# A change to a kernel

A Trainium2 kernel in raw Bass. Each change is traced through the code before it is run; then its result is given, and at the end why.

## The inputs

From the reference program:

~~~python
D_MODEL = 2048
BATCH = 1
SEQ = 256
DEPTH = 2
GRID_W = 64
CTX_LEN = 256
HEAD_DIM = 128
N_Q_HEADS = 8
N_KV_HEADS = 2
Q_PER_KV = N_Q_HEADS // N_KV_HEADS
ATTN_W = N_Q_HEADS * HEAD_DIM
KV_W = N_KV_HEADS * HEAD_DIM
Q_BLOCK = 128
ATTN_SCALE = HEAD_DIM ** -0.5
ROPE_THETA = 10000.0
AXIS_DIM = HEAD_DIM // 2
N_FREQ = AXIS_DIM // 2
CONV_CH = 1024
CONV_WIDTH = 31
CHUNK = 128
SGU_W = D_MODEL
SGU_GROUPS = 8
SGU_GW = SGU_W // SGU_GROUPS
EV_SPLITS = [KV_W, 2 * KV_W, 2 * KV_W + ATTN_W, 2 * KV_W + 2 * ATTN_W,
             2 * KV_W + 2 * ATTN_W + 2 * CONV_CH]
EV_IN = 2 * KV_W + 2 * ATTN_W + 3 * CONV_CH
EV_MIX = ATTN_W + CONV_CH
OD_IN = 3 * SGU_W
N_EVEN = (DEPTH + 1) // 2
N_ODD = DEPTH // 2
EPS = 1e-6
_first_inputs = first_inputs
_narrow_inputs = first_inputs
DEPTH_2 = 1
ATTN_HEADS = 8
ATTN_HEAD_DIM = 128
ATTN_WIDTH = ATTN_HEADS * ATTN_HEAD_DIM
SSM_WIDTH = D_MODEL // 4
SSM_GROUP = 16
SSM_GROUPS = SSM_WIDTH // SSM_GROUP
SSM_STATE = 64
DT_MIN = 1e-3
def setup_inputs(seed=0):
    out = dict(first_inputs(seed))
    for name, value in second_inputs(seed + 1).items():
        if name != "x":
            out[name + "_2"] = value
    return out
def setup_inputs(seed=0):
    import zlib
    import numpy as np
    out = dict(_drawn_inputs(seed))
    spreads = {}
    factors = {'b_ada_2': 8.0,
     'norm1_w_2': 8.0,
     'b_forget_2': 8.0,
     'q_norm_w_2': 8.0,
     'k_norm_w_2': 8.0,
     'ssm_A_re_2': 64.0,
     'ssm_A_im_2': 64.0,
     'ssm_log_dt_2': 64.0,
     'ssm_B_re_2': 64.0,
     'ssm_B_im_2': 64.0,
     'ssm_C_re_2': 64.0,
     'ssm_C_im_2': 64.0,
     'ssm_D_2': 8.0,
     'w_glu_2': 8.0,
     'b_glu_2': 8.0,
     'w_ssm_up_2': 3.148,
     'norm2_w_2': 8.0,
     'w_peer_q_2': 4.836,
     'peer_sub_keys_2': 4.858,
     'peer_u_2': 5.439,
     'peer_v_2': 4.847}
    for name, (base, spread) in spreads.items():
        noise = np.random.default_rng([zlib.crc32(name.encode()), seed]).standard_normal(out[name].shape)
        drawn = base * np.exp(spread * noise) if base else spread * noise
        out[name] = __import__('jax').numpy.asarray(drawn.astype(out[name].dtype))
    for name, factor in factors.items():
        out[name] = (out[name] * factor).astype(out[name].dtype)
    return out
~~~

## The kernel

This version passes the check below. Parts that the changes do not touch are left out, as marked.

~~~python
from contextlib import ExitStack
import concourse.bass as bass
from concourse import mybir
from concourse.alu_op_type import AluOpType as ALU
import numpy as np
F32 = mybir.dt.float32
U32 = mybir.dt.uint32
ACT = mybir.ActivationFunctionType
AX = mybir.AxisListType.X
P = 128
TOK = 256
D = 2048
DT = D // P
EPS = 1e-6
CHUNK = 2048
SLOTS = 4
HEADS = 8
HD = 128
# ... lines 19 to 21 left out
PADW = TOK + CONV_W - 1
SEL = 16
NSLOT = HEADS * SEL
# ... lines 25 to 35 left out
CHUNK0, UNIT0 = {}, {}
# ... lines 37 to 47 left out
PRE_GROUPS = 2
ADA = ["gate0", "shift1", "scale1", "gate1", "shift2", "scale2", "gate2", "shift3", "scale3", "gate3"]
NADA = 16 * (PRE_GROUPS + len(ADA))
MOD = {"shift0": 0, "scale0": 1, "shift0c": 2, "scale0c": 3}
MOD.update({n: 4 + i for i, n in enumerate(ADA)})
# ... lines 53 to 59 stand in the diff
VEC = {}
_at = 0
for _n, _w in (("cond", 48), ("ada_b", 192), ("norm_g0", 16), ("norm_g1", 16), ("final_g", 16), ("norm1_w", 16),
               ("norm2_w", 16), ("q_norm", 1), ("k_norm", 1), ("q_norm_2", 1), ("k_norm_2", 1),
# ... lines 64 to 69 left out
def constants():
    t = np.zeros((P, NCONST), np.float32)
    def put(name, a):
        a0, w = CONST[name]
        t[:, a0:a0 + w] = a
# ... lines 75 to 88 left out
    qpos = np.arange(2)[None, :, None] * P + np.arange(P)[:, None, None]
    put("mask", np.where(np.arange(TOK)[None, None, :] <= qpos, 0.0, NEG).reshape(P, -1))
    g = np.zeros((P, 4, 8))
    for p in range(P):
        for j in range(4):
# ... lines 94 to 99 stand in the diff
        def sb(name, shape, dt=F32):
            return ctx.enter_context(nc.sbuf_tensor(name, shape, dt))
        def sem(name):
            return ctx.enter_context(nc.semaphore(name))
        x = sb("x", [P, DT, TOK])
        h = sb("h", [P, DT, TOK])
        ring = sb("ring", [P, SLOTS, CHUNK])
        aring = sb("aring", [P, SLOTS, CHUNK])
        proj = sb("proj", [P, 48, TOK])
        acc = sb("acc", [P, 2, CHUNK])
        sq = sb("sq", [P, DT * TOK])
        att = sb("att", [P, CONV_T * PADW])
        cst = sb("cst", [P, NCONST])
        vec = sb("vec", [P, NVEC])
        mods = sb("mods", [P, 14 * 16])
        gs = sb("gs", [P, 16])
        cond = sb("cond", [P, 48])
# ... lines 117 to 122 stand in the diff
        G = [ctx.enter_context(nc.psum_tensor(f"G{i}", [P, 512], F32)) for i in range(2)]
        B6 = ctx.enter_context(nc.psum_tensor("B6", [P, 512], F32))
        B7 = ctx.enter_context(nc.psum_tensor("B7", [P, 512], F32))
        O = [B6, B7]
        def C(name):
            a, w = CONST[name]
            return cst[:, a:a + w]
        def V(name):
            a, w = VEC[name]
            return vec[:, a:a + w]
        def mod(name):
            return mods[:, 16 * MOD[name]:16 * MOD[name] + 16]
        def flat(ap):
            return ap.rearrange("p a b -> p (a b)")
# ... lines 137 to 140 left out
        ident, ones = C("ident"), C("ones")
# ... lines 142 to 145 left out
        head_sq_at = sq[:, 2048:4096]
        eps = small[:, 8:9]
# ... lines 148 to 152 left out
        consts_in, vecs_in, x_in, ctx_in = sem("consts_in"), sem("vecs_in"), sem("x_in"), sem("ctx_in")
        spatial_in, bs_in, keys_in, g3b_in = sem("spatial_in"), sem("bs_in"), sem("keys_in"), sem("g3b_in")
        w_in = [sem(f"w_in{s}") for s in range(SLOTS)]
        ada_in = [sem(f"ada_in{s}") for s in range(SLOTS)]
        unit_done, unit_evac = sem("unit_done"), sem("unit_evac")
        ada_pe_used, ada_dve_used = sem("ada_pe_used"), sem("ada_dve_used")
        cond_ready, pre_rows, pre_cols = sem("cond_ready"), sem("pre_rows"), sem("pre_cols")
        mod_sums, mod_copied, mods_ready = sem("mod_sums"), sem("mod_copied"), sem("mods_ready")
        dve_step = sem("dve_step")
# ... lines 162 to 167 stand in the diff
        pt_done, pt_copied, pv_done, o_read = sem("pt_done"), sem("pt_copied"), sem("pv_done"), sem("o_read")
        conv_normed, conv_act, mix_ready = sem("conv_normed"), sem("conv_act"), sem("mix_ready")
        gate_v_ready, vt_done, vt_copied = sem("gate_v_ready"), sem("vt_done"), sem("vt_copied")
        sgu_done, sgu_read, sgu_ready = sem("sgu_done"), sem("sgu_read"), sem("sgu_ready")
        f_done, f_exp_in, f_exp, f_ln_in, f_ln, cum_ready = (sem("f_done"), sem("f_exp_in"), sem("f_exp"),
                                                             sem("f_ln_in"), sem("f_ln"), sem("cum_ready"))
        trig_in, trig_out = sem("trig_in"), sem("trig_out")
        ssm_bc, ssm_bt, ssm_btc = sem("ssm_bc"), sem("ssm_bt"), sem("ssm_btc")
        ssm_bu, ssm_s, ssm_y, ssm_yd, ssm_g = (sem("ssm_bu"), sem("ssm_s"), sem("ssm_y"), sem("ssm_yd"), sem("ssm_g"))
        glu_ready, merged = sem("glu_ready"), sem("merged")
        g3_done, g3_ready = sem("g3_done"), sem("g3_ready")
        sc_done, sc_copied = sem("sc_done"), sem("sc_copied")
        ht_done, ht_copied = sem("ht_done"), sem("ht_copied")
        gexp_in, gexp_out, picks_ready = sem("gexp_in"), sem("gexp_out"), sem("picks_ready")
        u_in = [sem(f"u_in{s}") for s in range(SLOTS)]
        v_in = [sem(f"v_in{s}") for s in range(SLOTS)]
        gathers_begun = sem("gathers_begun")
        idx_set, dot_done, gelu_done, coef_ready, v_added = (sem("idx_set"), sem("dot_done"), sem("gelu_done"),
                                                             sem("coef_ready"), sem("v_added"))
        tile_step, conv_step, x_normed = sem("tile_step"), sem("conv_step"), sem("x_normed")
        out_ready, stored = sem("out_ready"), sem("stored")
        block = ctx.enter_context(nc.Block())
        @block.sync
        def _(sp):
            sp.dma_start(vec[:, :], vecs).then_inc(vecs_in, 16)
            sp.dma_start(flat(x[:, :, :]), xT).then_inc(x_in, 16)
            sp.dma_start(flat(craw), ctxT).then_inc(ctx_in, 16)
# ... lines 195 to 212 left out
            for tt in range(2):
                sp.wait_ge(out_ready, tt + 1)
                sp.dma_start(out[tt * P:(tt + 1) * P, :], flat(h[:, :, :])[:, tt * D:(tt + 1) * D]).then_inc(stored, 16)
            sp.wait_ge(stored, 32)
        @block.gpsimd
        def _(pool):
            def load(a, slot):
                pool.dma_start(aring[:, slot, :], ada[a]).then_inc(ada_in[slot], 16)
# ... lines 221 to 226 left out
            for s in range(SLOTS):
                pool.wait_ge(ada_pe_used, 16 * PRE_GROUPS - SLOTS + s + 1)
                load(16 * PRE_GROUPS + s, s)
            with pool.Fori(1, 16 * len(ADA) // SLOTS) as i:
                for s in range(SLOTS):
                    pool.wait_ge(ada_dve_used, SLOTS * i + s - SLOTS + 1)
# ... lines 233 to 236 left out
            pool.wait_ge(picks_ready, 1)
            pool.wait_ge(unit_done, NUNIT)
            pool.wait_ge(ada_dve_used, 16 * len(ADA))
            picks = flat(proj[:, 38:39, :]).bitcast(U32)
            def gather(n, s, before):
                if before is not None:
                    pool.wait_ge(dot_done, before)
                    pool.wait_ge(v_added, before)
                nc.gpsimd.tensor_copy(idx[:, s:s + 1], picks[:, bass.ds(n, 1)]).then_inc(idx_set, 1)
# ... lines 246 to 249 left out
                pool.indirect_dma_start(aring[:, s, :], None, peer_v, where).then_inc(v_in[s], 16)
# ... lines 251 to 255 left out
            pool.wait_ge(picks_ready, 2)
# ... lines 257 to 260 left out
        def _(pe):
# ... lines 262 to 269 left out
            def dense(name, rhss, k=DT, first=0, count=None, fresh=None):
                per = len(rhss)
                n = dict((a, b) for a, b, _ in STREAM)[name]
                count = n if count is None else count
                c0, u0 = CHUNK0[name] + first, UNIT0[name] + first * per
                def chunk(j, i):
                    c = c0 + j
                    pe.wait_ge(w_in[c % SLOTS], 16 * (c // SLOTS + 1) + 16 * i)
                    for e in range(per):
                        u = u0 + j * per + e
                        if u >= 2:
                            pe.wait_ge(unit_evac, u - 1 + i * SLOTS * per)
                        if name == "kv" and j == 0 and e == 1:
                            pe.wait_ge(hc_ready, 1)
                        unit(c % SLOTS, e * k * P if per * k == DT else 0, k, rhss[e], u, unit_bank(u),
                             fresh if j == 0 and e == 0 else None)
                whole = count // SLOTS
                if whole >= 2 and u0 >= 2 and (SLOTS * per) % 2 == 0:
                    with pe.Fori(0, whole) as i:
                        for j in range(SLOTS):
                            chunk(j, i)
                    for j in range(whole * SLOTS, count):
                        chunk(j, 0)
                else:
                    for j in range(count):
                        chunk(j, 0)
            sums = [0]
            def feature_sum(src, n, at_a_time=None, bank=B7):
                for t in range(n):
                    if t % (at_a_time or n) == 0:
                        sums[0] += 1
                        pe.wait_ge(sum_in, sums[0])
# ... lines 302 to 315 stand in the diff
                pe.wait_ge(rot_in, rots[0])
                for j, s in enumerate(srcs):
                    w = s.shape[-1]
                    mm = nc.tensor.matmul(M[:, j * w:(j + 1) * w], lhsT=C("rot"), rhs=s, start=True, stop=True)
                mm.then_inc(rot_done, 1)
            def mod_sum(g, units):
                pe.wait_ge(ada_dve_used, 16 * (g + 1))
                pe.wait_ge(unit_evac, units)
                for m in range(DT):
                    mm = nc.tensor.matmul(G[0][:, m:m + 1], lhsT=acc[:, g % 2, m * P:(m + 1) * P],
                                          rhs=ones[:, 0:1], start=True, stop=True)
                mm.then_inc(mod_sums, 1)
                pe.wait_ge(mod_copied, g + 1)
# ... lines 329 to 365 left out
            for g in range(PRE_GROUPS):
                if g > 0:
                    pe.wait_ge(pre_rows, g)
                for t in range(DT):
                    pe.wait_ge(ada_in[t % SLOTS], 16 * (4 * g + t // SLOTS + 1))
# ... lines 371 to 380 left out
                for m in range(DT):
                    mm = nc.tensor.matmul(B6[:, g * 32 + 2 * m:g * 32 + 2 * m + 2], lhsT=acc[0:2, g, m * P:(m + 1) * P],
                                          rhs=ident[0:2, 0:2], start=True, stop=True)
                mm.then_inc(pre_cols, 1)
# ... lines 385 to 400 stand in the diff
                    mm = nc.tensor.transpose(M[:, 1024 + kt * 256 + g * P:1024 + kt * 256 + (g + 1) * P],
                                             kv_vals[:, g, kt * P:(kt + 1) * P], ident)
            mm.then_inc(v_turned, 1)
            pe.wait_ge(v_ready, 1)
            vtok = sq[:, 3072:4096]
            def zb(first, count=1):
                dense("ev", [h], first=32 + first, count=count)
            def conv_mean():
                pe.wait_ge(unit_evac, UNIT0["ev"] + 34)
# ... lines 410 to 413 left out
            def conv_variance():
                pe.wait_ge(unit_evac, UNIT0["ev"] + 36)
# ... lines 416 to 419 left out
            attention(0, 4, lambda hh: proj[:, hh, :], lambda hh: kv_keys[:, hh // 4, :],
                      lambda hh, kt: vtok[:, kt * 256 + (hh // 4) * P:kt * 256 + (hh // 4 + 1) * P],
                      sq[:, 2048:3072], False,
                      {0: lambda: zb(0, 2), 1: conv_mean, 2: lambda: zb(2), 3: zb_after_mean, 4: conv_variance,
# ... lines 424 to 429 stand in the diff
            dense("od", [h], first=4, count=12)
            pe.wait_ge(unit_evac, UNIT0["od"] + 16)
            for t in range(DT):
                mm = nc.tensor.matmul(B7[:, 0:TOK], lhsT=ones, rhs=proj[:, t, :], start=(t == 0), stop=(t == DT - 1))
# ... lines 434 to 499 left out
            dense("w_in", [h], first=8, count=4)
            for q in range(1, 4):
                outputs_of_states(q - 1)
                turn_b(q)
                inputs_of_states(q)
# ... lines 505 to 514 stand in the diff
                    mm = nc.tensor.transpose(M[:, kt * 1024 + hh * P:kt * 1024 + (hh + 1) * P],
                                             proj[:, 20 + hh, kt * P:(kt + 1) * P], ident)
            mm.then_inc(v_turned, 1)
# ... lines 518 to 537 left out
            pe.wait_ge(ada_dve_used, 16 * len(ADA))
# ... lines 539 to 543 left out
            def turn_to_tokens(src, first):
                for b in range(4):
                    half = (b % 2) * 1024
                    if first + b >= 2:
                        pe.wait_ge(ht_copied, first + b - 1)
# ... lines 549 to 572 left out
        def _(act):
            def leave(u, dst, func, i=0, per=0, scale=1.0, bias=0.0):
                act.wait_ge(unit_done, u + 1 + i)
                nc.scalar.activation(dst, G[u % 2][:, 0:TOK], func, bias=bias, scale=scale).then_inc(unit_evac, 1)
# ... lines 577 to 587 left out
            def mod_out(g):
                act.wait_ge(mod_sums, g + 1)
                nc.scalar.activation(mods[:, 16 * (4 + g):16 * (5 + g)], G[0][:, 0:16], ACT.Copy).then_inc(mod_copied, 1)
            sums = [0]
            def std(n, count=1, bank=B7):
                sums[0] += count
                act.wait_ge(sum_done, sums[0])
                nc.scalar.activation(rstd[:, :], bank[:, 0:TOK], ACT.Sqrt, bias=eps, scale=1.0 / n).then_inc(std_ready, 1)
            def modulate(nth, shift):
                for t in range(DT):
                    act.wait_ge(h_scaled, 4 * nth + t // 4 + 1)
# ... lines 599 to 608 stand in the diff
                    act.wait_ge(nmax_ready, base + hh + 1)
                    if base == 0 and hh > 0:
                        act.wait_ge(pt_done, base + hh)
                    for qt in range(2):
                        src = M[:, qt * w:(qt + 1) * w] if nk == 4 else att[:, qt * w:(qt + 1) * w]
                        nc.scalar.activation(att[:, qt * w:(qt + 1) * w], src, ACT.Exp, bias=small[:, 2 + qt:3 + qt],
                                                 scale=scale, accum_out=small[:, 4 + qt:5 + qt]).then_inc(exp_done, 1)
                exps(0)
                for hh in range(HEADS):
# ... lines 618 to 620 left out
                    nc.scalar.activation(pt, M[:, 1024:1024 + nk * 256], ACT.Copy).then_inc(pt_copied, 1)
# ... lines 622 to 627 left out
            nc.scalar.activation(cond[:, :], V("cond"), ACT.Silu).then_inc(cond_ready, 1)
            act.wait_ge(trig_in, 1)
            nc.scalar.activation(small[:, 64:96], small[:, 64:96], ACT.Sin).then_inc(trig_out, 1)
            for g in range(PRE_GROUPS):
                act.wait_ge(ada_pe_used, 16 * (g + 1))
                nc.scalar.activation(acc[0:2, g, :], M[0:2, :], ACT.Copy).then_inc(pre_rows, 1)
# ... lines 634 to 637 left out
            for t in range(4):
                dst = (kv_keys if t < 2 else kv_vals)[:, t % 2, :]
                leave(2 * t, dst[:, 0:TOK], ACT.Copy)
# ... lines 641 to 654 stand in the diff
                act.wait_ge(conv_normed, 1)
                for t in range(CONV_T):
                    nc.scalar.activation(proj[:, 8 + t, :], proj[:, 8 + t, :], ACT.Silu, bias=V("ln_b")[:, t:t + 1],
                                         scale=V("ln_g")[:, t:t + 1]).then_inc(conv_act, 1)
            def zb(first, count=1):
# ... lines 660 to 663 left out
            softmax_steps(0, 4, sq[:, 2048:3072], HD ** -0.5,
                          {0: lambda: zb(0, 2), 2: lambda: zb(2), 3: lambda: zb(3),
                           4: lambda: std(CONV_T * P, count=2, bank=G[1]), 5: lambda: zb(4), 6: zb_and_conv,
                           7: lambda: zb(6, 2)})
            act.dma_start(att[:, 0:1024], wsT).then_inc(spatial_in, 16)
# ... lines 669 to 674 stand in the diff
            u = UNIT0["od"]
            leave_many(u, 0, 16, ACT.Gelu_apprx_tanh)
            mod_out(3)
            leave_many(u + 16, 16, 16, ACT.Gelu_apprx_tanh)
            std(D, count=2)
            mod_out(4)
            leave_many(u + 32, 32, 16, ACT.Silu)
            for b in range(4):
                act.wait_ge(vt_done, b + 1)
                half = (b % 2) * 1024
                nc.scalar.activation(sq[:, (b // 2) * D + (b % 2) * 1024:(b // 2) * D + (b % 2) * 1024 + 1024],
                                     M[:, half:half + 1024], ACT.Copy).then_inc(vt_copied, 1)
# ... lines 687 to 699 left out
            def copy_b(q):
                act.wait_ge(ssm_bt, q + 1)
                nc.scalar.activation(sq[:, 0:1024].rearrange("p (a b) -> p a b", a=2),
                                     M[:, :].rearrange("p (a b) -> p a b", a=2)[:, :, 0:512], ACT.Copy).then_inc(ssm_btc, 1)
            def gelu_y(q):
                act.wait_ge(ssm_yd, q + 1)
                nc.scalar.activation(proj[:, q, :], proj[:, q, :], ACT.Gelu).then_inc(ssm_g, 1)
            copy_b(0)
            leave_many(u + 4, 4, 4, ACT.Copy)
            leave_many(u + 8, 8, 4, ACT.Copy)
            for q in range(1, 4):
                copy_b(q)
                leave_many(u + 8 + 4 * q, 8 + 4 * q, 4, ACT.Copy)
# ... lines 713 to 720 stand in the diff
            nc.scalar.activation(flat(proj[:, 36:44, :]), M[:, :], ACT.Copy).then_inc(v_ready, 1)
            def ssm_up(first):
                for n in range(4 * first, 4 * first + 4):
                    leave(UNIT0["ssm_up"] + n, sq[:, n * TOK:(n + 1) * TOK] if n < 8 else proj[:, 20 + n, :], ACT.Copy)
            softmax_steps(8, 2, sq[:, 2048:2560], 1.0,
# ... lines 726 to 738 left out
            act.dma_start(flat(proj[:, 40:48, :]), keysT).then_inc(keys_in, 16)
# ... lines 740 to 742 left out
            def keep_scores(r):
                act.wait_ge(sc_done, r + 1)
                nc.scalar.activation(scores[:, r, :], O[r % 2][:, 0:TOK], ACT.Copy).then_inc(sc_copied, 1)
# ... lines 746 to 750 left out
            def to_tokens(dst, first):
                for b in range(4):
                    act.wait_ge(ht_done, first + b + 1)
                    half = (b % 2) * 1024
                    nc.scalar.activation(dst[:, (b // 2) * D + half:(b // 2) * D + half + 1024], M[:, half:half + 1024],
# ... lines 756 to 774 stand in the diff
            counts = {}
            def step(ins, on=None):
                s, key = (dve_step, "step") if on is None else (on, on.name)
                counts[key] = counts.get(key, 0) + 1
                ins.then_inc(s, 1)
                dve.wait_ge(s, counts[key])
# ... lines 781 to 806 left out
            def ada_group(g):
                if g < 2:
                    dve.wait_ge(pre_cols, 2)
                else:
                    dve.wait_ge(mod_sums, g - 1)
                v = 0 if g < 4 else 32
                a = acc[:, g % 2, :]
                def chunk(k, i):
                    s = k % SLOTS
                    dve.wait_ge(ada_in[s], 16 * (4 * (PRE_GROUPS + g) + 1 + i))
                    c = cond[:, bass.ds(v + s + SLOTS * i, 1)]
                    if k == 0 and isinstance(i, int):
                        V_.tensor_scalar(a, aring[:, s, :], c, None, ALU.mult).then_inc(ada_dve_used, 1)
                    else:
                        dve.wait_ge(ada_dve_used, 16 * g + s + SLOTS * i)
                        V_.scalar_tensor_tensor(out=a, in0=aring[:, s, :], scalar=c, in1=a, op0=ALU.mult,
                                                op1=ALU.add).then_inc(ada_dve_used, 1)
                for k in range(SLOTS):
                    chunk(k, 0)
# ... lines 826 to 843 stand in the diff
                t = tiles(head_sq_at[:, 0:n * TOK], n)
                step(tt(t, tiles(M[:, 0:n * TOK], n), over_tiles(C("sin"), n), ALU.mult))
                step(tt(src3, src3, over_tiles(C("cos"), n), ALU.mult))
                return tt(src3, src3, t, ALU.add)
            def softmax(base, nk, scale, finish, between={}):
                w = nk * P
                probs = att[:, 0:2 * w].rearrange("p (a b) -> p a b", a=2)
                def maxima(hh):
                    dve.wait_ge(s_done, base + hh + 1)
                    s = M[:, 0:2 * w].rearrange("p (a b) -> p a b", a=2)
                    if base:
                        if hh:
                            dve.wait_ge(pt_done, base + hh)
                        step(tt(probs, s, C("mask").rearrange("p (a b) -> p a b", a=2), ALU.add))
                        s = probs
                    step(V_.tensor_reduce(small[:, 0:2], s, AX, ALU.max))
                    step(V_.tensor_scalar(small[:, 2:4], small[:, 0:2], -scale, None, ALU.mult), on=nmax_ready)
                maxima(0)
                for hh in range(HEADS):
                    dve.wait_ge(exp_done, 2 * (base + hh + 1))
                    step(V_.reciprocal(small[:, 6:8], small[:, 4:6]))
                    step(V_.tensor_scalar(probs[:, 0, :], probs[:, 0, :], small[:, 6:7], None, ALU.mult))
                    step(V_.tensor_scalar(probs[:, 1, :], probs[:, 1, :], small[:, 7:8], None, ALU.mult), on=p_ready)
                    if hh + 1 < HEADS:
                        maxima(hh + 1)
                    dve.wait_ge(pv_done, base + hh + 1)
                    finish(hh, O[hh % 2][:, 0:TOK])
                    if hh in between:
                        between[hh]()
# ... lines 873 to 950 left out
            for v in range(2):
                step(tt(mods[:, 32 * v:32 * v + 32].rearrange("p (g m) -> p g m", g=2),
                        B6[:, 0:64].rearrange("p (g m v) -> p v g m", g=2, v=2)[:, v],
                        V("ada_b")[:, 0:32].rearrange("p (g m) -> p g m", g=2), ALU.add))
            norm_weight(gs[:, :], V("norm_g0"), mod("scale0"))
            dve.sem_inc(h_scaled, 4)
            norm_weight(S(176), V("norm_g0"), mod("scale0c"))
            affine(flat(hc), DT, S(176), mod("shift0c"))
# ... lines 959 to 966 stand in the diff
            padded = tiles(att[:, :], CONV_T)
            step(tt(padded[:, :, CONV_W // 2:CONV_W // 2 + TOK], proj[:, 8:16, :], proj[:, 16:24, :], ALU.mult))
            aflat, pflat = att[:, :], flat(proj[:, :, :])
            def conv_pairs(first, count):
                with dve.Fori(first, first + count) as i:
                    for k in range(CONV_W):
                        for e in range(2):
                            o = pflat[:, bass.ds((8 + e) * TOK + i * (2 * TOK), TOK)]
                            src = aflat[:, bass.ds(e * PADW + k + i * (2 * PADW), TOK)]
# ... lines 976 to 979 left out
                            else:
                                dve.wait_ge(conv_step, 2 * (k - 1) + e + 1 + i * (2 * CONV_W))
                                V_.scalar_tensor_tensor(out=o, in0=src, scalar=wk, in1=o, op0=ALU.mult,
# ... lines 983 to 994 stand in the diff
            conv = proj[:, 8:16, :]
            dve.sem_inc(sum_in, 1)
            counts[sum_in.name] += 1
            def conv_centre():
                centre(conv, CONV_T, 3, bank=G[1])
                square_sum(conv, CONV_T, dst=flat(proj[:, 16:24, :]))
# ... lines 1001 to 1007 stand in the diff
            dve.wait_ge(unit_evac, ev + 40)
            step(tt(conv[:, 6:8, :], conv[:, 6:8, :], proj[:, 38:40, :], ALU.mult), on=mix_ready)
            def square_four(j):
                step(tt(sq[:, 1024 * j:1024 * (j + 1)], flat(x[:, 4 * j:4 * j + 4, :]), flat(x[:, 4 * j:4 * j + 4, :]),
# ... lines 1012 to 1018 left out
            def normed_into_h(norm, scale):
                norm_weight(gs[:, :], norm, scale)
                root()
                for j in range(4):
                    four = slice(4 * j, 4 * j + 4)
                    step(tt(h[:, four, :], x[:, four, :], over_tiles(rstd[:, :], 4), ALU.mult), on=h_scaled)
# ... lines 1025 to 1030 stand in the diff
            od = UNIT0["od"]
            v = proj[:, 0:16, :]
            centre(v, DT, 6)
# ... lines 1034 to 1041 left out
            dve.wait_ge(unit_evac, od + 48)
# ... lines 1043 to 1045 left out
            for b in range(4):
                dve.wait_ge(sgu_done, b + 1)
                for e in range(2):
                    g = 2 * b + e
                    lo = (b % 2) * 1024 + e * 512
                    step(tt(tiles(flat(proj[:, 2 * g:2 * g + 2, :]), 4), tiles(M[:, lo:lo + 512], 4),
                            over_tiles(att[:, 1024 + g * P:1024 + (g + 1) * P], 4), ALU.add),
                         on=sgu_read if e else None)
# ... lines 1054 to 1068 left out
            gmask = C("gmask").rearrange("p (j g) -> p j g", j=4).unsqueeze(3).to_broadcast([P, 4, 8, 16])
            def expand(dst, name, q, on=None):
                src = square(V(name))[:, 4 * q:4 * q + 4, :].unsqueeze(2).to_broadcast([P, 4, 8, 16])
# ... lines 1072 to 1093 left out
            def ssm(q):
# ... lines 1095 to 1122 left out
                cross(w_im, zr, turn_sin, zi, turn_cos, ALU.add, on=ssm_s)
                dve.wait_ge(ssm_y, q + 1)
                step(V_.scalar_tensor_tensor(out=proj[:, q, :], in0=proj[:, q, :], scalar=V("ssm_D")[:, q:q + 1],
                                             in1=B6[:, 0:TOK], op0=ALU.mult, op1=ALU.add), on=ssm_yd)
# ... lines 1127 to 1136 stand in the diff
            def keep_attention(hh, o):
                step(V_.tensor_copy(proj[:, 12 + hh, :], o), on=o_read)
            softmax(8, 2, 1.0, keep_attention)
            ada_group(7)
# ... lines 1141 to 1172 left out
            iota = C("iota").unsqueeze(1).to_broadcast([P, 16, 16])
# ... lines 1174 to 1179 left out
            def pick_experts(tk, hh):
                here = slice(hh * SEL, (hh + 1) * SEL)
                pair = flat(proj[:, 16 + 2 * hh + tk:17 + 2 * hh + tk, :])
                pair3 = pair.rearrange("p (a b) -> p a b", a=16)
                step(tt(pair3, sv[tk][:, 2 * hh, :].unsqueeze(2).to_broadcast([P, 16, 16]),
                        sv[tk][:, 2 * hh + 1, :].unsqueeze(1).to_broadcast([P, 16, 16]), ALU.add))
                top16(pair, tv[tk][:, hh, :], tp[tk][:, here], 256)
                step(V_.tensor_copy(small[:, 16:48], si[tk][:, 2 * hh * SEL:(2 * hh + 2) * SEL]))
                step(V_.tensor_scalar(half_i[:, 0:16], tp[tk][:, here], 4, None, ALU.logical_shift_right))
                step(V_.tensor_scalar(half_i[:, 16:32], tp[tk][:, here], 15, None, ALU.bitwise_and))
                step(V_.tensor_copy(half_f, half_i))
                for s in range(2):
                    step(tt(pair3, half_f[:, s * 16:(s + 1) * 16].unsqueeze(2).to_broadcast([P, 16, 16]), iota,
                            ALU.is_equal))
                    step(tt(pair3, pair3, sif[:, s, :].unsqueeze(1).to_broadcast([P, 16, 16]), ALU.mult))
                    step(V_.tensor_reduce(chosen[:, s * 128 + hh * SEL:s * 128 + (hh + 1) * SEL], pair3, AX, ALU.add))
                step(V_.scalar_tensor_tensor(out=chosen[:, here], in0=chosen[:, here], scalar=128.0,
                                             in1=chosen[:, 128 + hh * SEL:128 + (hh + 1) * SEL], op0=ALU.mult, op1=ALU.add))
                at = tk * P + hh * SEL
                step(V_.tensor_copy(tile(38).bitcast(U32)[:, at:at + SEL], chosen[:, here]))
            def top_keys(tk, r):
                top16(proj[:, 16 + r, tk * P:(tk + 1) * P], sv[tk][:, r, :], si[tk][:, r * SEL:(r + 1) * SEL], P)
            def weigh_picks(tk):
                gw = tile(39)[:, tk * P:(tk + 1) * P]
                gw3 = gw.rearrange("p (h k) -> p h k", h=8)
                step(tt(gw3, tv[tk], tv[tk][:, :, 0:1].to_broadcast([P, 8, 16]), ALU.subtract), on=gexp_in)
                dve.wait_ge(gexp_out, tk + 1)
                step(V_.tensor_reduce(gsum[:, 0:8], gw3, AX, ALU.add))
                step(V_.reciprocal(gsum[:, 8:16], gsum[:, 0:8]))
                step(tt(gw3, gw3, gsum[:, 8:16].unsqueeze(2).to_broadcast([P, 8, 16]), ALU.mult), on=picks_ready)
            for hh in range(HEADS):
                dve.wait_ge(sc_copied, 2 * hh + 1)
# ... lines 1212 to 1226 stand in the diff
            dve.wait_ge(sc_done, 16)
            unused = flat(proj[:, 0:8, :])
            for tk in range(2):
                total = flat(h[:, :, :])[:, tk * D:(tk + 1) * D]
                tokens = sq[:, tk * D:(tk + 1) * D]
                def dot(i, s):
                    n = NSLOT * tk + s
                    dve.wait_ge(u_in[s], 16 * (NSLOT // SLOTS * tk + 1) + 16 * i)
                    if not (tk == 0 and s == 0):
                        dve.wait_ge(dot_done, n + SLOTS * i)
                    V_.tensor_tensor_reduce(out=unused, in0=tokens, in1=ring[:, s, :], scale=1.0, scalar=0.0,
                                            op0=ALU.mult, op1=ALU.add, accum_out=dots[:, s:s + 1]).then_inc(dot_done, 1)
                def add(i, s):
                    n = NSLOT * tk + s
                    dve.wait_ge(v_in[s], 16 * (NSLOT // SLOTS * tk + 1) + 16 * i)
                    dve.wait_ge(coef_ready, n + 1 + SLOTS * i)
                    if not (tk == 0 and s == 0):
# ... lines 1244 to 1255 stand in the diff
                step(tt(total, total, acc[:, tk, :], ALU.add), on=out_ready)
def kernel(**inputs):
    import concourse.bacc as bacc
# ... lines 1259 to 1269 left out
    ev = a["ev_w_in"][0]
# ... lines 1271 to 1282 left out
    def put(name, v):
        at, w = VEC[name]
        vecs[:, at:at + w] = v
# ... lines 1286 to 1316 left out
~~~

## The check

Each version is built for the chip and then run in the instruction-level simulator with its race detector on. The run must end, and the outputs must be finite and agree with the reference within bounds. A version can fail by a data race, a semaphore race, a deadlock, NaN or inf, wrong values, a read of memory that it has not written, or a refusal by the build. The simulator fills memory that was never written with NaN and refuses most reads of bytes that still belong to an earlier tile.

## Change 1, to the kernel above

~~~diff
--- before.py
+++ after.py
@@ -53,7 +53,7 @@
 CONST = {}
 _at = 0
 for _n, _w in (("ident", 128), ("ones", 128), ("rot", 128), ("cos", TOK), ("sin", TOK), ("mask", 2 * TOK),
-               ("gmask", 32), ("iota", 16)):
+               ("gmask", 32), ("iota", 16), ("head_col", 2 * HEADS - 1)):
     CONST[_n] = (_at, _w)
     _at += _w
 NCONST = _at
@@ -94,6 +94,7 @@
             g[p, j, 2 * j + p // 64] = 1.0
     put("gmask", g.reshape(P, 32))
     put("iota", np.arange(16.0)[None, :])
+    put("head_col", np.arange(2 * HEADS - 1)[None, :] == HEADS - 1)
     return t
 def build(nc, xT, ctxT, consts, vecs, weights, ada, keysT, wsT, bs, g3_bias, peer_u, peer_v, out):
     with ExitStack() as ctx:
@@ -117,6 +118,7 @@
         rstd = sb("rstd", [P, TOK])
         small = sb("small", [P, 192])
         powers = sb("powers", [P, 8, 2, 16])
+        head_rows = sb("head_rows", [HEADS, 2, TOK])
         idx = sb("idx", [P, SLOTS], U32)
         dots = sb("dots", [P, 3 * SLOTS])
         M = ctx.enter_context(nc.psum_tensor("M", [P, 2048], F32))
@@ -162,6 +164,7 @@
         sum_in, sum_done, std_ready = sem("sum_in"), sem("sum_done"), sem("std_ready")
         h_scaled, h_ready, hc_ready = sem("h_scaled"), sem("h_ready"), sem("hc_ready")
         head_sq, head_sums, head_std = sem("head_sq"), sem("head_sums"), sem("head_std")
+        head_inv, head_spread, head_used = sem("head_inv"), sem("head_spread"), sem("head_used")
         rot_in, rot_done, qk_ready = sem("rot_in"), sem("rot_done"), sem("qk_ready")
         v_turned, v_ready = sem("v_turned"), sem("v_ready")
         s_done, nmax_ready, exp_done, p_ready = sem("s_done"), sem("nmax_ready"), sem("exp_done"), sem("p_ready")
@@ -302,14 +305,23 @@
                     mm = nc.tensor.matmul(bank[:, 0:TOK], lhsT=ones, rhs=src[:, t * TOK:(t + 1) * TOK],
                                           start=(t == 0), stop=(t == n - 1))
                 mm.then_inc(sum_done, 1)
-            heads_n = [0]
-            def head_sum(n):
+            heads_n = [0, 0]
+            def head_sum(n, squares=head_sq_at, row=0):
                 heads_n[0] += 1
                 pe.wait_ge(head_sq, heads_n[0])
-                for j in range(n // 2):
-                    mm = nc.tensor.matmul(M[:, j * 512:(j + 1) * 512], lhsT=ones, rhs=head_sq_at[:, j * 512:(j + 1) * 512],
-                                          start=True, stop=True)
+                for j in range(n):
+                    mm = nc.tensor.matmul((B6 if row else M)[0:HEADS, 0:TOK],
+                                          lhsT=C("head_col")[:, HEADS - 1 - j:2 * HEADS - 1 - j],
+                                          rhs=squares[:, j * TOK:(j + 1) * TOK], start=(j == 0), stop=(j == n - 1))
                 mm.then_inc(head_sums, 1)
+            def head_rows_spread(n, row=0):
+                heads_n[1] += 1
+                pe.wait_ge(head_inv, heads_n[1])
+                for j in range(n):
+                    mm = nc.tensor.matmul(M[:, j * TOK:(j + 1) * TOK],
+                                          lhsT=ident[0:HEADS, j:j + 1].to_broadcast([HEADS, P]),
+                                          rhs=head_rows[:, row, :], start=True, stop=True)
+                mm.then_inc(head_spread, 1)
             rots = [0]
             def rotate(srcs):
                 rots[0] += 1
@@ -385,16 +397,19 @@
             dense("kv", [h, hc], fresh=0)
             dense("ev", [h], first=0, count=8)
             head_sum(4)
-            dense("ev", [h], first=8, count=8)
+            dense("ev", [h], first=8, count=2)
+            head_rows_spread(4)
+            dense("ev", [h], first=10, count=6)
             rotate([kv_keys[:, g, 0:TOK] for g in range(2)])
             dense("ev", [h], first=16, count=8)
             dense("ev", [h], first=24, count=2)
             head_sum(8)
-            dense("ev", [h], first=26, count=2)
+            dense("ev", [h], first=26, count=1)
+            head_rows_spread(8)
+            dense("ev", [h], first=27, count=1)
             rotate([flat(proj[:, 0:8, :])[:, j * 512:(j + 1) * 512] for j in range(4)])
             dense("ev", [h], first=28, count=4)
             mod_sum(0, UNIT0["ev"] + 32)
-            mod_sum(1, UNIT0["ev"] + 32)
             pe.wait_ge(qk_ready, 1)
             for g in range(KV):
                 for kt in range(4):
@@ -424,6 +439,7 @@
                        5: lambda: zb(4), 6: zb_after_variance, 7: lambda: zb(6, 2)})
             pe.wait_ge(mix_ready, 1)
             dense("ev_out", [proj])
+            mod_sum(1, UNIT0["od"])
             mod_sum(2, UNIT0["od"])
             feature_sum(sq, DT, 4)
             dense("od", [h], first=0, count=4, fresh=1)
@@ -505,10 +521,13 @@
                 dense("w_in", [h], first=8 + 4 * q, count=4)
             outputs_of_states(3)
             dense("w_in", [h], first=24, count=4)
-            head_sum(8)
-            head_sum(8)
+            head_sum(8, sq, row=0)
+            head_sum(8, row=1)
+            head_rows_spread(8, row=0)
             pe.wait_ge(ssm_g, 4)
             dense("glu", [proj, proj, proj, proj], k=4)
+            pe.wait_ge(head_used, 1)
+            head_rows_spread(8, row=1)
             pe.wait_ge(qk_ready, 2)
             for hh in range(HEADS):
                 for kt in range(2):
@@ -599,10 +618,11 @@
                     nc.scalar.activation(h[:, t, :], h[:, t, :], ACT.Identity, bias=shift[:, t:t + 1],
                                          scale=gs[:, t:t + 1]).then_inc(h_ready, 1)
             hn = [0]
-            def head_stds(n):
+            def head_stds(row=0):
                 hn[0] += 1
                 act.wait_ge(head_sums, hn[0])
-                nc.scalar.activation(head_sq_at[:, 0:n * TOK], M[:, 0:n * TOK], ACT.Sqrt, bias=eps, scale=1.0 / HD).then_inc(head_std, 1)
+                nc.scalar.activation(head_rows[:, row, :], (B6 if row else M)[0:HEADS, 0:TOK], ACT.Sqrt,
+                                     bias=eps[0:HEADS, :], scale=1.0 / HD).then_inc(head_std, 1)
             def softmax_steps(base, nk, pt, scale, between={}):
                 w = nk * P
                 def exps(hh):
@@ -641,14 +661,13 @@
                 leave(2 * t + 1, dst[:, TOK:2 * TOK], ACT.Copy)
             u = UNIT0["ev"]
             leave_many(u, 8, 8, ACT.Copy)
-            head_stds(4)
+            head_stds()
             leave_many(u + 8, 16, 8, ACT.Sigmoid)
             leave_many(u + 16, 0, 8, ACT.Copy)
             leave_many(u + 24, 24, 2, ACT.Silu)
-            head_stds(8)
+            head_stds()
             leave_many(u + 26, 26, 6, ACT.Silu)
             mod_out(0)
-            mod_out(1)
             act.wait_ge(v_turned, 1)
             nc.scalar.activation(sq[:, 3072:4096], M[:, 1024:2048], ACT.Copy).then_inc(v_ready, 1)
             def conv_silu():
@@ -669,6 +688,7 @@
             act.dma_start(att[:, 1024:2048], bs.partition_broadcast(P)).then_inc(bs_in, 16)
             act.wait_ge(mods_ready, 1)
             leave_gated(UNIT0["ev_out"], mod("gate0"))
+            mod_out(1)
             mod_out(2)
             std(D)
             modulate(1, mod("shift1"))
@@ -713,8 +733,8 @@
                 gelu_y(q - 1)
             leave_many(u + 24, 24, 4, ACT.Copy)
             gelu_y(3)
-            head_stds(8)
-            head_stds(8)
+            head_stds(0)
+            head_stds(1)
             for t in range(4):
                 leave(UNIT0["glu"] + t, proj[:, 28 + t, :], ACT.Sigmoid, bias=V("b_glu")[:, t:t + 1])
             act.wait_ge(v_turned, 2)
@@ -756,19 +776,24 @@
                                          ACT.Copy).then_inc(ht_copied, 1)
             to_tokens(sq, 0)
             to_tokens(flat(acc[:, :, :]), 4)
-            for tt in range(2):
-                act.wait_ge(gexp_in, tt + 1)
-                g = flat(proj[:, 39:40, :])[:, tt * P:(tt + 1) * P]
+            gw = flat(proj[:, 39:40, :])
+            def gate_exp(tk):
+                act.wait_ge(gexp_in, tk + 1)
+                g = gw[:, tk * P:(tk + 1) * P]
                 nc.scalar.activation(g, g, ACT.Exp).then_inc(gexp_out, 1)
-            gw = flat(proj[:, 39:40, :])
-            act.wait_ge(picks_ready, 2)
-            with act.Fori(0, 2 * NSLOT // SLOTS) as i:
-                for s in range(SLOTS):
-                    act.wait_ge(dot_done, SLOTS * i + s + 1)
-                    nc.scalar.activation(dots[:, SLOTS + s:SLOTS + s + 1], dots[:, s:s + 1], ACT.Gelu).then_inc(gelu_done, 1)
-                    act.wait_ge(gelu_done, SLOTS * i + s + 1)
-                    nc.scalar.activation(dots[:, 2 * SLOTS + s:2 * SLOTS + s + 1], gw[:, bass.ds(SLOTS * i + s, 1)],
-                                         ACT.Copy, scale=dots[:, SLOTS + s:SLOTS + s + 1]).then_inc(coef_ready, 1)
+                act.wait_ge(picks_ready, tk + 1)
+            def coefficients(first, end):
+                with act.Fori(first // SLOTS, end // SLOTS) as i:
+                    for s in range(SLOTS):
+                        act.wait_ge(dot_done, SLOTS * i + s + 1)
+                        nc.scalar.activation(dots[:, SLOTS + s:SLOTS + s + 1], dots[:, s:s + 1], ACT.Gelu).then_inc(gelu_done, 1)
+                        act.wait_ge(gelu_done, SLOTS * i + s + 1)
+                        nc.scalar.activation(dots[:, 2 * SLOTS + s:2 * SLOTS + s + 1], gw[:, bass.ds(SLOTS * i + s, 1)],
+                                             ACT.Copy, scale=dots[:, SLOTS + s:SLOTS + s + 1]).then_inc(coef_ready, 1)
+            gate_exp(0)
+            coefficients(0, HEADS * SLOTS)
+            gate_exp(1)
+            coefficients(HEADS * SLOTS, 2 * NSLOT)
         @block.vector
         def _(dve):
             V_ = nc.vector
@@ -826,18 +851,34 @@
                 with dve.Fori(1, 16 // SLOTS) as i:
                     for k in range(SLOTS):
                         chunk(k, i)
+            def ada_part(g, first, count):
+                v = 0 if g < 4 else 32
+                a = acc[:, g % 2, :]
+                for k in range(first, first + count):
+                    dve.wait_ge(ada_in[k % SLOTS], 16 * (4 * (PRE_GROUPS + g) + 1 + k // SLOTS))
+                    c = cond[:, v + k:v + k + 1]
+                    if k == 0:
+                        V_.tensor_scalar(a, aring[:, k % SLOTS, :], c, None, ALU.mult).then_inc(ada_dve_used, 1)
+                    else:
+                        dve.wait_ge(ada_dve_used, 16 * g + k)
+                        V_.scalar_tensor_tensor(out=a, in0=aring[:, k % SLOTS, :], scalar=c, in1=a, op0=ALU.mult,
+                                                op1=ALU.add).then_inc(ada_dve_used, 1)
             def mods_from(g):
                 dve.wait_ge(mod_copied, g + 1)
                 m = mods[:, 16 * (4 + g):16 * (5 + g)]
                 step(tt(m, m, V("ada_b")[:, 16 * (2 + g):16 * (3 + g)], ALU.add), on=mods_ready)
             def norm_weight(dst, norm, scale):
                 step(V_.scalar_tensor_tensor(out=dst, in0=scale, scalar=1.0, in1=norm, op0=ALU.add, op1=ALU.mult))
-            def head_norm(src, n, weight):
-                step(tt(head_sq_at[:, 0:n * TOK], src, src, ALU.mult), on=head_sq)
+            def head_squares(src, n, dst=head_sq_at):
+                step(tt(dst[:, 0:n * TOK], src, src, ALU.mult), on=head_sq)
+            def head_inverse(row=0):
                 counts["head"] = counts.get("head", 0) + 1
                 dve.wait_ge(head_std, counts["head"])
-                step(V_.reciprocal(head_sq_at[:, 0:n * TOK], head_sq_at[:, 0:n * TOK]))
-                return V_.scalar_tensor_tensor(out=src, in0=src, scalar=weight, in1=head_sq_at[:, 0:n * TOK],
+                step(V_.reciprocal(head_rows[:, row, :], head_rows[:, row, :]), on=head_inv)
+            def head_scale(src, n, weight):
+                counts["spread"] = counts.get("spread", 0) + 1
+                dve.wait_ge(head_spread, counts["spread"])
+                return V_.scalar_tensor_tensor(out=src, in0=src, scalar=weight, in1=M[:, 0:n * TOK],
                                                op0=ALU.mult, op1=ALU.mult)
             def rope(src3, n, nth):
                 dve.wait_ge(rot_done, nth)
@@ -959,8 +1000,9 @@
             dve.sem_inc(hc_ready, 1)
             ada_group(0)
             dve.wait_ge(unit_evac, UNIT0["ev"])
-            step(head_norm(sq[:, 0:1024], 4, V("k_norm")), on=rot_in)
-            ada_group(1)
+            head_squares(sq[:, 0:1024], 4)
+            head_inverse()
+            step(head_scale(sq[:, 0:1024], 4, V("k_norm")), on=rot_in)
             step(rope(kv_keys[:, :, 0:TOK], 2, 1))
             ev = UNIT0["ev"]
             dve.wait_ge(unit_evac, ev + 16)
@@ -983,12 +1025,13 @@
                                                         op1=ALU.add).then_inc(conv_step, 1)
             conv_pairs(0, 3)
             dve.wait_ge(unit_evac, ev + 24)
-            step(head_norm(flat(proj[:, 0:8, :]), 8, V("q_norm")), on=rot_in)
+            head_squares(flat(proj[:, 0:8, :]), 8)
+            head_inverse()
+            step(head_scale(flat(proj[:, 0:8, :]), 8, V("q_norm")), on=rot_in)
             conv_pairs(3, 1)
             dve.wait_ge(conv_step, CONV_T * CONV_W)
             step(rope(proj[:, 0:8, :], 8, 2), on=qk_ready)
             mods_from(0)
-            mods_from(1)
             dve.wait_ge(unit_evac, ev + 32)
             def gate_attention(hh, o):
                 step(tt(proj[:, hh, :], o, proj[:, 24 + hh, :], ALU.mult), on=o_read)
@@ -1001,7 +1044,10 @@
             def conv_scale():
                 root()
                 step(tt(conv, conv, over_tiles(rstd[:, :], CONV_T), ALU.mult), on=conv_normed)
-            softmax(0, 4, HD ** -0.5, gate_attention, {2: conv_centre, 5: conv_scale})
+            softmax(0, 4, HD ** -0.5, gate_attention,
+                    {0: lambda: ada_part(1, 0, 3), 1: lambda: ada_part(1, 3, 2), 2: conv_centre,
+                     3: lambda: ada_part(1, 5, 3), 4: lambda: ada_part(1, 8, 2), 5: conv_scale,
+                     6: lambda: ada_part(1, 10, 3), 7: lambda: ada_part(1, 13, 3)})
             dve.wait_ge(conv_act, CONV_T)
             dve.wait_ge(unit_evac, ev + 38)
             step(tt(conv[:, 0:6, :], conv[:, 0:6, :], proj[:, 32:38, :], ALU.mult))
@@ -1025,6 +1071,7 @@
             counts[h_scaled.name] = 4
             ada_group(2)
             add_residual("ev_out")
+            mods_from(1)
             mods_from(2)
             normed_into_h(V("norm_g1"), mod("scale1"))
             ada_group(3)
@@ -1127,10 +1174,15 @@
             for q in range(4):
                 ssm(q)
             wi = UNIT0["w_in"]
+            keys_, queries = flat(proj[:, 4:12, :]), flat(proj[:, 12:20, :])
             dve.wait_ge(unit_evac, wi + 12)
-            step(head_norm(flat(proj[:, 4:12, :]), 8, V("k_norm_2")))
+            head_squares(keys_, 8, dst=sq)
             dve.wait_ge(unit_evac, wi + 20)
-            step(head_norm(flat(proj[:, 12:20, :]), 8, small[:, 9:10]), on=qk_ready)
+            head_squares(queries, 8)
+            head_inverse(0)
+            head_inverse(1)
+            step(head_scale(keys_, 8, V("k_norm_2")), on=head_used)
+            step(head_scale(queries, 8, small[:, 9:10]), on=qk_ready)
             dve.wait_ge(unit_evac, UNIT0["glu"] + 4)
             y4 = flat(proj[:, 0:4, :])
             step(tt(y4, y4, flat(proj[:, 28:32, :]), ALU.mult), on=glu_ready)
@@ -1212,15 +1264,12 @@
                 for tk in range(2):
                     top_keys(tk, 2 * hh)
                 dve.wait_ge(sc_copied, 2 * hh + 2)
-                for tk in range(2):
-                    top_keys(tk, 2 * hh + 1)
-                    if hh < HEADS - 1 and tk == 1:
-                        pick_experts(0, hh)
-                        pick_experts(1, hh)
-            pick_experts(0, HEADS - 1)
+                top_keys(0, 2 * hh + 1)
+                if hh < HEADS - 1:
+                    top_keys(1, 2 * hh + 1)
+                pick_experts(0, hh)
             weigh_picks(0)
-            pick_experts(1, HEADS - 1)
-            weigh_picks(1)
+            top_keys(1, 2 * HEADS - 1)
             dve.wait_ge(unit_done, NUNIT)
             dve.wait_ge(ht_copied, 4)
             step(V_.memset(flat(h[:, :, :]), 0.0))
@@ -1244,12 +1293,19 @@
                         dve.wait_ge(v_added, n + SLOTS * i)
                     V_.scalar_tensor_tensor(out=total, in0=aring[:, s, :], scalar=dots[:, 2 * SLOTS + s:2 * SLOTS + s + 1],
                                             in1=total, op0=ALU.mult, op1=ALU.add).then_inc(v_added, 1)
-                with dve.Fori(0, NSLOT // SLOTS) as i:
+                def round_of(i):
                     for s in range(SLOTS):
                         dot(i, s)
                         if s > 0:
                             add(i, s - 1)
                     add(i, SLOTS - 1)
+                if tk == 0:
+                    for hh in range(HEADS):
+                        round_of(hh)
+                        pick_experts(1, hh)
+                    weigh_picks(1)
+                with dve.Fori(HEADS if tk == 0 else 0, NSLOT // SLOTS) as i:
+                    round_of(i)
                 dve.wait_ge(v_added, NSLOT * (tk + 1))
                 step(tt(total, total, att[:, 0:D], ALU.mult))
                 dve.wait_ge(ht_copied, 8)
~~~

### Trace

1. Hunks in order.
- Constants: `head_col`, 15 columns, a one at index 7. SBUF `head_rows` [8,2,256]. Semaphores `head_inv`, `head_spread`, `head_used`.
- PE: `head_sum` writes `M[0:8,0:256]` or `B6[0:8,0:256]`; new `head_rows_spread` writes `M`; the ev dense calls are split; `mod_sum(1)` moves after ev_out; the second block's head sums and spreads are reordered.
- ACT: `head_stds` writes `head_rows`; `mod_out(1)` moves; the gate exp is split around `coefficients`.
- DVE: `ada_part` runs inside the first softmax; `head_norm` becomes three functions; `mods_from(1)` moves; `pick_experts(1, hh)` and `weigh_picks(1)` move between dot rounds.

2. `head_sum` arithmetic. `lhsT=C("head_col")[:, HEADS - 1 - j:2 * HEADS - 1 - j]` is 8 wide, from 7-j to 14-j. The one sits at relative column j, so only output row j receives head j. j=0 takes columns 0..7, j=7 takes 7..14, inside 15. `start=(j == 0)` clears the bits and the rest accumulate over the same quadrant and columns. With n=4, rows 4..7 hold zero, so sqrt(eps) and its reciprocal are finite.

3. Spread. `ident[0:HEADS, j:j + 1].to_broadcast([HEADS, P])` is 8 by 128 and the moving operand is 8 by 256, both starting at partition 0. The result is row j on all 128 partitions. Two outputs share each 512-column bank, each with `start=True`; the second clears bits, not data, by the Trainium skill's PSUM page, and nothing accumulates afterwards. `head_scale` has one PSUM input, `in1=M[...]`, which is legal.

4. First key norm. Chain: DVE `head_sq`=1, PE sums, `head_sums`=1, ACT reads M and writes row 0, `head_std`=1, DVE reciprocal on `head_inv`=1, PE spread, `head_spread`=1, DVE reads M, `rot_in`=1, PE rotates into M. Every reuse of M has a wait. Can it hang? PE reaches `head_rows_spread(4)` after units 8 and 9. ACT has drained the first eight and needs only `head_sums` 1; DVE needs `ada_group(0)` and `unit_evac` of kv. No back edge exists.

5. First query norm. `head_sum(8)` waits `head_sq` 2, which DVE sends after `step(rope(kv_keys...))`, so the rope's read of M is finished. ACT's second write of `head_rows` row 0 follows `head_sums` 2, itself behind DVE's wait for `head_spread` 1, so PE's earlier read is complete. Unit 26 needs the evacuation of unit 24, which ACT does before `head_stds`. The spread fills all 2048 columns of M; rotate waits `rot_in` 2.

6. Are the split dense calls consistent? 8+2+6+8+2+1+1+4 = 32 chunks, contiguous in `first`. Counts 2, 6 and 1 give `whole` below 2, so the plain branch runs with the same slot and wait formulas.

7. `ada_part(1, ...)` pieces: 0-2, 3-4, 5-7, 8-9, 10-12, 13-15, which is 16. For k=5: slot 1, `ada_in` wait 16*(12+1+1), `ada_dve_used` wait 21, column v+5; these match `chunk`. It lacks the `pre_cols` wait; does acc[:,1] race with PE's reading? `ada_group(0)` earlier on DVE ran `dve.wait_ge(pre_cols, 2)`. Ordered.

8. Moved `mod_sum(1, UNIT0["od"])`: it needs `ada_dve_used` 32, reached by softmax head 7, and the evacuation of every ev_out unit. ACT's `mod_out(1)` follows `leave_gated`, which reads only gate0. `ada_group(2)` waits `mod_sums` 1, already met; `ada_group(3)` waits 2, so acc[:,1] is not overwritten early. shift1 (group 1) is biased by `mods_from(1)` before `normed_into_h` raises `h_scaled`; ACT modulates after that. The moved reader finds its data.

9. Second-block norms. `head_squares(keys_, 8, dst=sq)` overwrites sq[0:1024], which `copy_b` filled for PE. `ssm(3)` waits `ssm_y` 4, and PE's outputs come after its inputs. B6 is read by `in1=B6[:, 0:TOK]` under a step before `head_sq` 3 and 4, so `head_sum(8, row=1)` finds it free.
ACT takes `head_stds(0)` and `(1)` before the glu leaves. PE runs both sums, then spread row 0 (`head_inv` 3), then glu, then `head_used` 1, then spread row 1. DVE's key scale needs `head_spread` 3 only. glu needs `ssm_g` 4, which ACT sends before `head_stds(0)`. No cycle; M is rewritten only after `head_used`. B6's later use in attention follows `qk_ready` 2, and DVE had waited `head_std` 4.

10. Picks. The new order is `top_keys(0,15)`, `pick_experts(0,7)`, `weigh_picks(0)`, `top_keys(1,15)`. `pick_experts(0,7)` scribbles tile 30; the row still wanted is tile 31. `pick_experts(1,7)` scribbles tile 31 much later. For hh below 7, both tokens' top keys precede `pick_experts(0, hh)`. Safe.

11. Do the token-1 tables survive the dot rounds? New writes before their reads include the memset of h, `unused` = proj[0:8], dots, h sums and gathers. The placement of `sv`, `si`, `tv`, `tp`, `chosen` is in left-out lines. The earlier version already ran `pick_experts(1, 7)` after `picks_ready` 1, when gathers may fill the rings. The printed waits `sc_done` 16 and `ht_copied` 4 show proj[0:8] and h still being read by PE while tables are formed, which makes them unlikely homes. Scratch rewritten within one pick is harmless: `add(i, 3)` waits `coef_ready`, hence dot 3 is finished, and picks end in a stepped wait.

12. Dot loop: rounds 0..7 unrolled, then `Fori(8, 32)`, which is 32 rounds. ACT: `Fori(0, 8)`, `gate_exp(1)`, `Fori(8, 64)`. DVE's `weigh_picks(1)` raises `gexp_in` 2 after 32 dots and adds; ACT has issued 32 coefficients and waits exactly there. `picks_ready` 2 releases ACT, and Pool for n=128 on. Does Pool race on tile 38? It reads columns below 128 while DVE writes 128+16hh. Tile 39 halves are disjoint likewise.

13. Space: growth is 60 + 2048 bytes per partition. Printed buffers total about 201,340 bytes of about 208 KiB; `vec` is partly unseen, so the total cannot be formed. Three more semaphores stay small against the 256 on the core, of which some are reserved.

14. Forecast: no fault emerges from the printed lines. The riskiest new access is `head_rows_spread(8, row=1)` over M while keys are scaled, closed by `pe.wait_ge(head_used, 1)`. The residual doubt is the unseen placement of the pick tables and the size of `vec`. A pass is expected.

Verdict before the run: it passes the check (chance of passing: 83 in 100).

### Result

The version passed the check.

## Why change 1 passed

A near version failed with a data race:

~~~text
PsumBankConflict: PSUM bank conflict (core 0): Activation READ(M) and the earlier PE WRITE(M) both use PSUM bank 1, partitions 0-31, and nothing orders them: the earlier instruction is PE instruction #3242 and engine Activation is only synchronized with PE instructions through #3238.
Prior Instruction I-3282 :  PE Matmult out=[dt.float32@M_set+768:[[2048, 128], [1, 256]]] in=[dt.float32@head_rows_set:[[512, 8], [1, 256]], dt.float32@cst_set+3:[[1471, 8], [0, 128]]] start_tensor_calc=True stop_tensor_calc=True tile_size=(32, 128) tile_position=(0, 0) 
[cut]
~~~

From that version to this one:

~~~diff
--- before.py
+++ after.py
@@ -311,5 +311,5 @@
                 pe.wait_ge(head_sq, heads_n[0])
                 for j in range(n):
-                    mm = nc.tensor.matmul(M[0:HEADS, row * 512:row * 512 + TOK],
+                    mm = nc.tensor.matmul((B6 if row else M)[0:HEADS, 0:TOK],
                                           lhsT=C("head_col")[:, HEADS - 1 - j:2 * HEADS - 1 - j],
                                           rhs=squares[:, j * TOK:(j + 1) * TOK], start=(j == 0), stop=(j == n - 1))
@@ -622,5 +622,5 @@
                 hn[0] += 1
                 act.wait_ge(head_sums, hn[0])
-                nc.scalar.activation(head_rows[:, row, :], M[0:HEADS, row * 512:row * 512 + TOK], ACT.Sqrt,
+                nc.scalar.activation(head_rows[:, row, :], (B6 if row else M)[0:HEADS, 0:TOK], ACT.Sqrt,
                                      bias=eps[0:HEADS, :], scale=1.0 / HD).then_inc(head_std, 1)
             def softmax_steps(base, nk, pt, scale, between={}):
~~~

The tightest place is the second block, where `head_sum(8, sq, row=0)` and `head_sum(8, row=1)` run before `head_rows_spread(8, row=0)`. That spread waits only for `head_inv` 3. DVE raises it after `head_std` 3, which proves that ACT has read the row 0 sums; it says nothing of ACT's row 1 read, which raises `head_std` 4. The eight spread outputs cover all four banks of `M`.

The line that keeps this safe is `(B6 if row else M)[0:HEADS, 0:TOK]`, in both the PE sum and `head_stds`. Row 1 lies in `B6`, which the spread does not touch.

The near version had row 1 at `M[0:HEADS, row * 512:row * 512 + TOK]`, columns 512 to 767, bank 1. The message names the PE write at `M+768`, with `head_rows` as moving operand and weights from `cst_set+3`: the spread's j=3 output, also bank 1, partitions 0-31. ACT was synchronized with PE only through #3238, likely the last row 1 sum, four before #3242. By the code, j=2 would also overwrite those sums. The Trainium skill's PSUM page has the same rule as the message: two engines on one bank and quadrant need ordering, whatever the columns.

The row 1 spread over `M` is held by `pe.wait_ge(head_used, 1)`. No chip run is shown.

The trace in hindsight. The forecast was right, but step 9 reached it without asking the deciding question: whether ACT's row 1 read is ordered with the row 0 spread. It showed `B6` free for the sum, not why the sum must stay out of `M`.

Step 2, "j=0 takes columns 0..7, j=7 takes 7..14": the ends are swapped. The slice from `HEADS - 1 - j` gives j=0 columns 7..14 and j=7 columns 0..7; both still lie inside the 15, so the conclusion stands.

Step 9, "M is rewritten only after `head_used`": the row 0 spread rewrites `M` earlier, on `head_inv` 3. Step 9, "needs `head_spread` 3 only": on DVE the key scale also follows `head_inverse(1)`, which waits for `head_std` 4.

Step 14 named the row 1 spread; `head_used` does close that. Steps 11 and 13 rested on left-out lines, the table placement and the size of `vec`. The pass settles both for the simulator and the build; the printed buffers without `vec` do total 201,340 bytes.

To carry over. When sums for two rows are taken together and the first row's result is spread over a whole PSUM tensor, check that the wait before the spread also covers the other engine's read of the second row, or that this row lies in a bank the spread does not write.
